# Hybrid trunk of FFN, HGRN, gMLP and memory attention, split-precision matmuls

A Trainium2 kernel in raw Bass, and a series of changes to it. Each change is traced through the code, then its result is given.

Every weight block is one unit of a lane: the sync engine loads it into `raw[:, j]`, ScalarE's `hi` rounds it into `w_hi[:, j]`, VectorE's `lo` writes the difference to `w_lo[:, j]`, and PE's `unit` accumulates three products into an `acc` bank. Four lanes form a quad, and `w_loaded`, `w_hi_ready`, `w_lo_ready` and `unit_done` count units through the pipeline. `raw` is allocated in a `with` block that closes early, and `w_lo` lies on its bytes, so `load` refills a lane only after `unit_done` shows that its previous unit has finished. Eight quads first produce keys and values, which gpsimd stores to DRAM scratch; the FFN, HGRN and gMLP phases follow. `acc_read` frees the `acc` banks, while the `mix` banks carry transposes, row statistics and mixing results.

## The inputs

The reference program's inputs, by name, type and shape:

~~~text
x: float32 [1, 512, 1024]
mem: float32 [1, 256, 1024]
mem_norm: float32 [1024]
lb_logits: float32 [3, 1024]
ffn1_norm: float32 [2, 1024]
ffn1_w_in: float32 [2, 1024, 5632]
ffn1_w_out: float32 [2, 2816, 1024]
mix_norm: float32 [2, 1024]
mem_w_kv: float32 [2, 1024, 2048]
hgrn_w_in: float32 [1, 1024, 5120]
hgrn_gnorm: float32 [1, 128]
hgrn_w_out: float32 [1, 2048, 1024]
gmlp_w_in: float32 [1, 1024, 5120]
gmlp_ln_g: float32 [1, 2048]
gmlp_ln_b: float32 [1, 2048]
gmlp_w_s: float32 [1, 8, 128, 128]
gmlp_b_s: float32 [1, 8, 128]
gmlp_w_out: float32 [1, 3072, 1024]
ffn2_norm: float32 [2, 1024]
ffn2_w_in: float32 [2, 1024, 5632]
ffn2_w_out: float32 [2, 2816, 1024]
final_norm: float32 [1024]
~~~

## The kernel

This version passes the check below. Parts that the changes do not touch are left out, as marked.

~~~python
from contextlib import ExitStack
import numpy as np
import concourse.bass as bass
from concourse import mybir
from concourse.alu_op_type import AluOpType as ALU
F32 = mybir.dt.float32
F32R = mybir.dt.float32r
I32 = mybir.dt.int32
ACT = mybir.ActivationFunctionType
AX_X = mybir.AxisListType.X
P = 128
EPS = 1e-6
D = 1024
DB = D // P
T = 512
MEM = 256
MB = MEM // P
FF = 2816
FB = FF // P
HEADS = 8
CHUNK = 64
NCH = T // CHUNK
TB = T // P
GW = 2048
GB = GW // P
GROUPS = 8
XH = 4
XSCALE = 256 ** -0.5
KU = 8
LANES = 4
VECTORS = (("mem_norm", DB), ("ffn1_norm", 2 * DB), ("mix_norm", 2 * DB), ("ffn2_norm", 2 * DB),
           ("final_norm", DB), ("lb_logits", 3 * DB), ("hgrn_gnorm", 1), ("gmlp_ln_g", GB), ("gmlp_ln_b", GB))
ROWS = {}
# ... lines 34 to 37 left out
NROWS = _at
# ... lines 39 to 42 left out
    def __init__(self, units, groups):
        self.q0, self.g0 = Phase.quad, Phase.group
        self.units, self.groups = units, groups
        Phase.quad += units // LANES
        Phase.group += groups
    @property
    def end_quad(self):
        return self.q0 + self.units // LANES
def hybrid_trunk(nc, a, out):
# ... lines 52 to 58 left out
    LAST_QUAD = Phase.quad
    def blocks_of(w):
        return w.rearrange("(kb p) c -> p kb c", p=P)
# ... lines 62 to 66 left out
    OUT_ROWS = {"ffn_out": [(0, 0, 8), (8, 8, 8), (16, 16, FB - 16)],
                "hgrn_out": [(8, 16, 8), (0, 0, 8)],
                "gmlp_out": [(16, 16, 8), (0, 0, 8), (8, 8, 8)]}
    GAINS = [ROWS["ffn1_norm"], ROWS["mix_norm"], ROWS["ffn2_norm"],
             ROWS["ffn1_norm"] + DB, ROWS["mix_norm"] + DB, ROWS["ffn2_norm"] + DB, ROWS["final_norm"]]
    k_scratch = nc.dram_tensor("k_scratch", (32, P, MEM), F32).ap()
    v_scratch = nc.dram_tensor("v_scratch", (32, P, MEM), F32).ap()
    with ExitStack() as ctx:
        def sb(name, shape, dt=F32):
            return ctx.enter_context(nc.sbuf_tensor(name, shape, dt))
        sems = {}
        def sem(name):
            if name not in sems:
                sems[name] = ctx.enter_context(nc.semaphore(name))
            return sems[name]
        x = sb("x", [P, DB, T])
        with nc.sbuf_tensor("raw", [P, LANES, KU, P], F32) as raw:
# ... lines 84 to 96 left out
        with nc.sbuf_tensor("h_hi", [P, DB, T], F32R) as h_hi, nc.sbuf_tensor("h_lo", [P, DB, T], F32R) as h_lo:
# ... lines 98 to 100 left out
        with nc.sbuf_tensor("act_hi", [P, 24, T], F32R) as act_hi, nc.sbuf_tensor("act_lo", [P, 24, T], F32R) as act_lo:
            pass
        work = sb("work", [P, 48, T])
        acc = [ctx.enter_context(nc.psum_tensor(f"acc{i}", [P, T], F32)) for i in range(LANES)]
        mix = [ctx.enter_context(nc.psum_tensor(f"mix{i}", [P, T], F32)) for i in range(4)]
# ... lines 106 to 113 left out
        def f32(ap):
            return ap.bitcast(F32)
        def loop(eng, lo, hi, body):
            if hi - lo == 1:
                body(lo)
            else:
                with eng.Fori(lo, hi) as it:
                    body(it)
        def stand_alone(eng):
            eng.sem_inc(sem("wait_passed"), 1)
        def ahead(q, j):
            return (q, j + 2) if j + 2 < LANES else (q + 1, j - 2)
        def blocks_ahead(kind, r, g):
            rows = OUT_ROWS[kind]
            return rows[(r + (g >= 2)) % len(rows)][2]
# ... lines 129 to 146 left out
            def load(self, pool):
                pool.wait_ge(unit_done, LANES * self.ph.q0)
                for j in range(LANES):
                    pool.wait_ge(sem(f"k_stored{j}"), 16 * 8)
                    pool.wait_ge(sem(f"kv_stored{j}"), 16 * 8)
                b = 16 * self.layer
                pool.dma_start(self.kT, k_scratch[b:b + DB].rearrange("b p m -> p b m")).then_inc(sem("kv_loaded"), 16)
                pool.dma_start(self.v.rearrange("p b mb c -> p b (mb c)"),
                               v_scratch[b + DB:b + 2 * DB].rearrange("b p m -> p b m")).then_inc(sem("kv_loaded"), 16)
# ... lines 156 to 248 left out
        class Hgrn:
# ... lines 250 to 307 left out
            def unit_of(self, h, j):
                return LANES * (self.ph.q0 + 2 + h) + j
# ... lines 310 to 423 left out
            def pool(self, pool, h, j, own, mixer, finish):
# ... lines 425 to 435 left out
                if j == 2 and own:
                    pool.wait_ge(sem("f_ready"), h + 1)
                    stand_alone(pool)
                    pool.tensor_scalar(self.k, tmp[:, 3, :], -1.0, 1.0, ALU.mult, ALU.add).then_inc(sem("k_ready"), 1)
                if j == 3 and own:
                    if mixer:
# ... lines 442 to 451 left out
        class Gmlp:
# ... lines 453 to 500 left out
            def v_vector(self, dve, it, j, first=False):
                c = LANES * it + j
                if not (first and j == 0):
                    b = (j - 1) % 2
                    dve.wait_ge(unit_done, LANES * (self.ph.q0 + 2) + c)
                    if not first or j == 3:
                        dve.wait_ge(sem("v_blk_turned"), c - 2)
                    dve.tensor_tensor(tmp[:, b, :], acc[(j - 1) % LANES][:], rstd[:], ALU.mult).then_inc(acc_read, 1)
            def v_stats(self, dve, it, j):
                if j >= 2:
# ... lines 511 to 514 left out
            def v_stats_end(self, dve):
# ... lines 516 to 519 left out
                dve.tensor_scalar(self.v_rstd.rearrange("p (n z) -> p n z", z=1), self.mean_var[:, :, 1:2], EPS, None,
                                  ALU.add).then_inc(sem("v_var"), 1)
                dve.wait_ge(sem("v_std"), 1)
                dve.reciprocal(self.v_rstd, self.v_rstd).then_inc(sem("v_rstd"), 1)
            def v_scalar(self, act, it, j, first=False):
                c = LANES * it + j
                if not (first and j < 2):
                    act.wait_ge(sem("v_blk_turned"), c - 1)
                    act.activation(work[:, c - 2, :], mix[(j - 2) % 2][:], ACT.Copy).then_inc(sem("v_stored"), 1)
                if not (first and j < 1):
                    act.wait_ge(acc_read, self.ph.g0 + 2 * XH + c)
                    b = (j - 1) % 2
                    act.activation(tmp[:, b, :], tmp[:, b, :], ACT.Gelu).then_inc(sem("v_gelu"), 1)
            def u_vector(self, dve, it, j):
# ... lines 534 to 537 left out
                else:
                    dve.wait_ge(sem("v_blk_turned"), GB)
                dve.tensor_tensor(tmp[:, j % 2, :], acc[j][:], rstd[:], ALU.mult).then_inc(acc_read, 1)
            def u_scalar(self, act, it, j):
                c = LANES * it + j
                act.wait_ge(acc_read, self.ph.g0 + 2 * XH + GB + c + 1)
                act.activation(work[:, 24 + c, :], tmp[:, j % 2, :], ACT.Gelu).then_inc(sem("u_ready"), 1)
# ... lines 545 to 563 left out
            def mix_vector(self, dve, bt, j):
# ... lines 565 to 569 left out
                dve.scalar_tensor_tensor(q_row[:], self.row_sums[:, g, :], vecs[:, bass.ds(ROWS["gmlp_ln_b"] + m, 1)],
                                         bs_all[:, g, :], ALU.mult, ALU.add).then_inc(sem("q_row_ready"), 1)
                dve.wait_ge(sem("q_row_ready"), m + 1)
                dve.wait_ge(sem("mixing_done"), m + 1)
                t = tmp[:, 4 + j % 2, :]
                dve.scalar_tensor_tensor(t.rearrange("p (n t) -> p n t", n=TB),
                                         mix[j % 2][:].rearrange("p (n t) -> p n t", n=TB),
                                         vecs[:, bass.ds(ROWS["gmlp_ln_g"] + m, 1)],
                                         q_row[:].rearrange("p (o t) -> p o t", o=1).to_broadcast([P, TB, P]),
                                         ALU.mult, ALU.add).then_inc(sem("mixed_ready"), 1)
            def rest_vector(self, dve, bt, j):
                m, t = LANES * bt + j, tmp[:, 4 + j % 2, :]
                dve.wait_ge(sem("mix_hi"), m + 1)
                dve.tensor_tensor(act_lo[:, m, :], t, f32(act_hi[:, m, :]), ALU.subtract).then_inc(sem("mix_lo"), 1)
# ... lines 584 to 589 left out
            def mix_scalar(self, act, bt, j):
                m = LANES * bt + j
                act.wait_ge(sem("mix_prod"), m + 1)
                act.activation(act_hi[:, m, :], tmp[:, 4 + j % 2, :], ACT.Copy).then_inc(sem("mix_hi"), 1)
        v_stats_sb = sb("v_stats_sb", [P, TB, 4, 6])
        in_phases = [i for i, (kind, _) in enumerate(phases) if kind.endswith("_in")]
# ... lines 596 to 603 left out
        def _(sp):
            for mb in range(MB):
                sp.dma_start(mem_raw[:, mb, :], a["mem"][0, mb * P:(mb + 1) * P, :]).then_inc(sem(f"mem_loaded{mb}"), 16)
            def load(q, j, src, nkb=KU, fresh=False):
                if not fresh:
                    sp.wait_ge(unit_done, LANES * q + j - 3)
                    stand_alone(sp)
                sp.dma_start(raw[:, j, 0:nkb, :], src).then_inc(w_loaded[j], 16)
            def cols(block):
                return bass.ds(block * P, P)
            for layer in range(2):
                def kv_body(it, fresh=False):
                    for j in range(LANES):
                        if fresh and j == 3:
                            sp.dma_start(x_raw, a["x"][0].rearrange("(tb p) c -> p tb c", p=P)).then_inc(sem("x_loaded"), 16)
                        load(4 * layer + it, j, kv_w[layer][:, :, cols(LANES * it + j)], fresh=fresh)
# ... lines 620 to 626 left out
                    def body(it):
                        for j in range(LANES):
                            load(ph.q0 + it, j, w[:, :, cols((j % 2) * FB + 2 * it + j // 2)])
# ... lines 630 to 632 left out
                    def body(it):
                        for j in range(LANES):
                            load(ph.q0 + it, j, w[:, :, cols(4 * DB + LANES * it + j)])
                    loop(sp, 0, 2, body)
                    def body(h):
                        for j in range(LANES):
                            load(ph.q0 + 2 + h, j, w[:, :, cols(DB * j + h)])
# ... lines 640 to 643 left out
                        def body(it):
                            for j in range(LANES):
                                load(ph.q0 + first_quad + it, j, w[:, :, cols(at + LANES * it + j)])
# ... lines 647 to 650 left out
                    def body(it):
                        for r, (w0, _, nkb) in enumerate(rows):
                            for g in range(LANES):
                                load(ph.q0 + len(rows) * it + r, g, w[:, w0:w0 + nkb, cols(LANES * it + g)], nkb)
# ... lines 655 to 657 left out
            for tb in range(TB):
                sp.wait_ge(sem("rows_by_vector" if tb % 2 == 0 else "rows_by_scalar"), tb // 2 + 1)
                sp.dma_start(out_v[:, tb, :], out_rows[:, tb, :]).then_inc(sem("stored"), 16)
            sp.wait_ge(sem("stored"), 16 * TB)
        @block.tensor
        def _(pe):
            pe.wait_ge(sem("consts"), 4)
            for mb in range(MB):
                pe.wait_ge(sem(f"mem_loaded{mb}"), 16)
                for kb in range(DB):
                    m = pe.transpose(mix[kb // 2][:, (kb % 2) * MEM + mb * P:(kb % 2) * MEM + (mb + 1) * P],
                                     mem_raw[:, mb, kb * P:(kb + 1) * P], ident[:])
                    if mb == MB - 1 and kb % 2:
                        m.then_inc(sem("mem_turned"), 1)
            pe.wait_ge(sem("gain_loaded"), 16)
            pe.transpose(acc[2][:, 0:DB], vec_rows[0:DB, :], ident[0:DB, 0:DB]).then_inc(sem("vecs_turned"), 1)
            def turn_vectors():
                pe.wait_ge(sem("mem_rstd_wide"), MB)
                for mb in range(MB):
                    pe.matmul(acc[3][:, mb * P:(mb + 1) * P], tmp[:, 5, mb * P:(mb + 1) * P], ident[:], start=True,
                              stop=True)
                pe.wait_ge(sem("rows_loaded"), 16 * (len(VECTORS) - 1))
                pe.transpose(acc[3][:, MEM:MEM + NROWS], vec_rows[0:NROWS, :],
                             ident[0:NROWS, 0:NROWS]).then_inc(sem("vecs_turned"), 1)
            def turn_x(u):
                if u == 0:
                    pe.wait_ge(sem("x_loaded"), 16)
                if u >= 2:
                    pe.wait_ge(sem("x_ready"), u - 1)
                for tb in range(TB):
                    m = pe.transpose(mix[2 + u % 2][:, tb * P:(tb + 1) * P], x_raw[:, tb, u * P:(u + 1) * P], ident[:])
                m.then_inc(sem("x_turned"), 1)
            def unit(q, j, operands, bank, start, stop, each=None):
                pe.wait_ge(w_lo_ready, LANES * q + j + 1)
                last = len(operands) - 1
                for i, (hi, lo) in enumerate(operands):
                    if each:
                        each(i)
                    pe.matmul(bank, w_hi[:, j, i, :], hi, start=(start and i == 0), stop=False)
                    pe.matmul(bank, w_hi[:, j, i, :], lo, start=False, stop=False)
                    m = pe.matmul(bank, w_lo[:, j, i, :], hi, start=False, stop=(stop and i == last))
                m.then_inc(unit_done, 1)
            mem_parts = [(mem_hi[:, k, :], mem_lo[:, k, :]) for k in range(DB)]
            def mem_block(k):
                pe.wait_ge(sem("mem_lo_ready"), k // 2 + 1)
            def kv_turn(q, j, first=False):
                n = LANES * q + j
                pe.wait_ge(acc_read, n + 1)
                if not (first and j < 2):
                    pe.wait_ge(sem("v_staged"), n - 1)
                for mb in range(MB):
                    m = pe.transpose(mix[j % 2][:, mb * P:(mb + 1) * P], tmp[:, j, mb * P:(mb + 1) * P], ident[:])
                m.then_inc(sem("kv_turned"), 1)
            def kv_body(it, first=False):
                for j in range(LANES):
                    if first and j == 2:
                        pe.wait_ge(sem("vecs_ready"), 1)
                    if first and j == 3:
                        pe.wait_ge(sem("vecs_ready"), 2)
                    if not first:
                        pe.wait_ge(acc_read, LANES * it + j - 3)
                    unit(it, j, mem_parts, acc[j][:, 0:MEM], True, True, mem_block if first and j == 0 else None)
                    if first and j == 1:
                        turn_vectors()
                    if j:
                        kv_turn(it, j - 1, first)
                    elif not first:
                        kv_turn(it - 1, 3)
                    if type(it) is int and it < 2:
                        turn_x(LANES * it + j)
            kv_body(0, first=True)
            kv_body(1)
            loop(pe, 2, 8, kv_body)
            kv_turn(7, 3)
            h_parts = [(h_hi[:, k, :], h_lo[:, k, :]) for k in range(DB)]
            def in_unit(ph, s, it, j, first=False):
                def each(i):
                    pe.wait_ge(h_lo_ready, DB * s + i + 1)
                pe.wait_ge(acc_read, ph.g0 + LANES * it + j - 3)
                unit(ph.q0 + it, j, h_parts, acc[j][:], True, True, each if first and j == 0 else None)
                if first and j == 0:
                    if s == 0:
                        pe.wait_ge(sem("v_staged"), 32)
                    pe.wait_ge(sq_sum_ready, DB * (s + 1))
                    pe.matmul(mix[3][:], ones[:], sq_sum, start=True, stop=True).then_inc(ss_done, 1)
            s = n_ffn = 0
            for i, (kind, ph) in enumerate(phases):
                if kind == "ffn_in":
                    def body(it, first=False):
                        for j in range(LANES):
                            in_unit(ph, s, it, j, first)
                    body(0, first=True)
                    loop(pe, 1, FB // 2, body)
                elif kind == "hgrn_in":
                    att, hg = mixes[i]
                    for u in range(12):
                        in_unit(ph, s, u // LANES, u % LANES, first=(u == 0))
                        att.tensor(pe, u)
                    def body(h, finish=True):
                        for j in range(LANES):
                            in_unit(ph, s, 2 + h, j)
                            hg.tensor(pe, h, j, finish)
                    body(1, finish=False)
                    loop(pe, 2, HEADS, body)
                elif kind == "gmlp_in":
                    att, gm = mixes[i]
                    for u in range(12):
                        in_unit(ph, s, u // LANES, u % LANES, first=(u == 0))
                        gm.setup_tensor(pe, u)
                        if u >= 8:
                            gm.v_tensor(pe, 0, u - 8, first=True)
                        att.tensor(pe, u)
                    def v_body(it):
                        for j in range(LANES):
                            in_unit(ph, s, 2 + it, j)
                            gm.v_tensor(pe, it, j)
# ... lines 774 to 778 left out
                    def u_body(it):
                        for j in range(LANES):
                            in_unit(ph, s, 6 + it, j)
                            gm.mix_tensor(pe, it - 1, j)
                    u_body(1)
                    loop(pe, 2, 4, u_body)
                else:
                    rows = OUT_ROWS[kind]
                    def body(it, beside=None):
                        for r, (_, a0, nkb) in enumerate(rows):
                            parts = [(act_hi[:, a0 + k, :], act_lo[:, a0 + k, :]) for k in range(nkb)]
                            for g in range(LANES):
                                def each(k):
                                    if kind == "ffn_out":
                                        pe.wait_ge(act_lo_ready, FB * n_ffn + a0 + k + 1)
                                    elif a0 == 16:
                                        pe.wait_ge(sem("o_mem_lo"), 2 * XH * (n_ffn // 2 + 1))
                                    elif kind == "hgrn_out":
                                        pe.wait_ge(sem("o_lo"), k + 1)
                                    else:
                                        pe.wait_ge(sem("mix_lo"), a0 + k + 1)
                                if r == 0:
                                    pe.wait_ge(acc_read, ph.g0 + LANES * it + g - 3)
                                unit(ph.q0 + len(rows) * it + r, g, parts, acc[g][:], r == 0, r == len(rows) - 1,
                                     each if g == 0 and (beside is not None or kind == "ffn_out") else None)
                                if beside and r == 0:
                                    beside(g)
                                if s == len(in_phases) and r == len(rows) - 1:
                                    turn_out(it, g)
# ... lines 808 to 839 left out
        def _(dve):
            def lo(q, j, nkb=KU):
                dve.wait_ge(w_hi_ready, LANES * q + j + 1)
                dve.tensor_tensor(w_lo[:, j, 0:nkb], raw[:, j, 0:nkb], f32(w_hi[:, j, 0:nkb]), ALU.subtract).then_inc(w_lo_ready, 1)
            dve.wait_ge(sem("vecs_turned"), 1)
            dve.tensor_copy(vecs[:, 0:DB], acc[2][:, 0:DB]).then_inc(sem("vecs_ready"), 1)
            dve.wait_ge(sem("vecs_ready"), 1)
            def mem_rest(n):
                pr = slice(2 * n, 2 * n + 2)
                dve.wait_ge(sem("mem_hi_ready"), n + 1)
                dve.tensor_tensor(mem_lo[:, pr, :], mem_g[:, pr, :], f32(mem_hi[:, pr, :]),
                                  ALU.subtract).then_inc(sem("mem_lo_ready"), 1)
            for kb in range(DB):
                dve.wait_ge(sem("mem_turned"), kb // 2 + 1)
                g = ROWS["mem_norm"] + kb
                dve.tensor_scalar(mem_g[:, kb, :], mix[kb // 2][:, (kb % 2) * MEM:(kb % 2 + 1) * MEM], vecs[:, g:g + 1],
                                  None, ALU.mult).then_inc(sem("mem_gained"), 1)
                if kb == 3:
                    lo(0, 0)
# ... lines 859 to 863 left out
            dve.wait_ge(sem("mem_squared"), MB)
            dve.tensor_scalar(mss, mss, 1.0 / D, EPS, ALU.mult, ALU.add).then_inc(sem("mem_var"), 1)
            dve.wait_ge(sem("mem_std"), 1)
            dve.reciprocal(mss, mss).then_inc(sem("mem_rstd"), 1)
# ... lines 868 to 872 left out
            dve.wait_ge(sem("vecs_turned"), 2)
            dve.tensor_copy(rstd[:, 0:MEM], acc[3][:, 0:MEM]).then_inc(sem("mem_rstd_ready"), 1)
            dve.tensor_copy(vecs[:], acc[3][:, MEM:MEM + NROWS]).then_inc(sem("vecs_ready"), 1)
            dve.wait_ge(sem("mem_rstd_ready"), 1)
            def take_x(u):
                dve.wait_ge(sem("x_turned"), u + 1)
                dve.tensor_copy(x[:, u, :], mix[2 + u % 2][:]).then_inc(sem("x_ready"), 1)
            def lower_bounds():
# ... lines 881 to 888 left out
                dve.wait_ge(sem("lb_exp"), 1)
                dve.tensor_tensor(top, e[0], e[1], ALU.add).then_inc(sem("lb_step"), 1)
                dve.wait_ge(sem("lb_step"), 3)
                dve.tensor_tensor(top, top, e[2], ALU.add).then_inc(sem("lb_step"), 1)
                dve.wait_ge(sem("lb_step"), 4)
                dve.reciprocal(top, top).then_inc(sem("lb_step"), 1)
                dve.wait_ge(sem("lb_step"), 5)
                dve.tensor_tensor(small[:, 24:32], e[0], top, ALU.mult).then_inc(sem("lb_step"), 1)
                dve.wait_ge(sem("lb_step"), 6)
                dve.tensor_scalar(small[:, 32:40], small[:, 24:32], -1.0, 1.0, ALU.mult, ALU.add).then_inc(sem("lb_step"), 1)
                dve.wait_ge(sem("lb_step"), 7)
            def gained(s, m_, t):
                g = GAINS[s] + m_
                dve.tensor_scalar(t, x[:, m_, :], vecs[:, bass.ds(g, 1)], None, ALU.mult).then_inc(xg_ready, 1)
            def h_rest(s, m_, t):
                dve.wait_ge(h_hi_ready, DB * s + m_ + 1)
                dve.tensor_tensor(h_lo[:, m_, :], t, f32(h_hi[:, m_, :]), ALU.subtract).then_inc(h_lo_ready, 1)
            def kv_body(it, first=False):
                def take(j):
                    dve.wait_ge(unit_done, LANES * it + j + 1)
                    if not first:
                        dve.wait_ge(sem(f"k_stored{j}"), 16 * it)
                        dve.wait_ge(sem("kv_turned"), LANES * it + j - 3)
                    dve.tensor_tensor(tmp[:, j, 0:MEM], acc[j][:, 0:MEM], rstd[:, 0:MEM], ALU.mult).then_inc(acc_read, 1)
                    if type(it) is int and it < 2:
                        take_x(LANES * it + j)
                for j in range(LANES):
                    if first and j == 1:
                        lo(0, 3)
                    if j:
                        take(j - 1)
                    if j == 1:
                        dve.wait_ge(sem("x_ready"), it + 1)
                        gained(0, it, tmp[:, 4, :])
                    if j == 2:
                        h_rest(0, it, tmp[:, 4, :])
                    if not (first and j < 2):
                        lo(*ahead(it, j))
                take(3)
# ... lines 928 to 931 left out
            def norm_stats(s):
                dve.wait_ge(ss_done, s + 1)
                dve.tensor_scalar(rstd[:], mix[3][:], 1.0 / D, EPS, ALU.mult, ALU.add).then_inc(var_ready, 1)
                dve.wait_ge(std_ready, s + 1)
                dve.reciprocal(rstd[:], rstd[:]).then_inc(rstd_ready, 1)
                dve.wait_ge(rstd_ready, s + 1)
            s = n_ffn = 0
            for i, (kind, ph) in enumerate(phases):
                if kind == "ffn_in":
                    if i == 0:
                        for j in range(LANES):
                            dve.wait_ge(sem(f"k_stored{j}"), 16 * 8)
                            dve.wait_ge(sem(f"kv_stored{j}"), 16 * 8)
                    def body(it, first=False):
                        f0 = FB * n_ffn + 2 * it
                        def gate(j):
                            dve.wait_ge(unit_done, LANES * (ph.q0 + it) + j + 1)
                            dve.tensor_tensor(tmp[:, j, :], acc[j][:], rstd[:], ALU.mult).then_inc(acc_read, 1)
                        def up(j):
                            gate(j)
                            dve.wait_ge(acc_read, ph.g0 + LANES * it + j + 1)
                            dve.wait_ge(silu_done, f0 + j // 2 + 1)
                            dve.tensor_tensor(tmp[:, j, :], tmp[:, j, :], tmp[:, j - 1, :], ALU.mult).then_inc(prod_done, 1)
                        def rest(j):
                            f = 2 * it + j // 2
                            dve.wait_ge(act_hi_ready, f0 + j // 2 + 1)
                            dve.tensor_tensor(act_lo[:, f, :], tmp[:, j, :], f32(act_hi[:, f, :]),
                                              ALU.subtract).then_inc(act_lo_ready, 1)
                        lo(ph.q0 + it, 2)
                        if first:
                            norm_stats(s)
                        gate(0)
                        lo(ph.q0 + it, 3)
                        up(1)
                        lo(ph.q0 + it + 1, 0)
                        rest(1)
                        gate(2)
                        lo(ph.q0 + it + 1, 1)
                        up(3)
                        rest(3)
                    body(0, first=True)
                    loop(dve, 1, FB // 2, body)
                elif kind == "hgrn_in":
                    att, hg = mixes[i]
                    for u in range(12):
                        if u == 1:
                            norm_stats(s)
                        att.vector(dve, u)
                        if u >= 8:
                            hg.vector(dve, 0, u - 8, True, False, False)
                        lo(*ahead(ph.q0 + u // LANES, u % LANES))
                    def body(h, finish=True):
                        for j in range(LANES):
                            hg.vector(dve, h, j, True, True, finish)
                            lo(*ahead(ph.q0 + 2 + h, j))
                    body(1, finish=False)
                    loop(dve, 2, HEADS, body)
# ... lines 989 to 998 left out
                    def v_body(it):
                        for j in range(LANES):
                            gm.v_vector(dve, it, j)
                            gm.v_stats(dve, it, j)
                            lo(*ahead(ph.q0 + 2 + it, j))
# ... lines 1004 to 1029 left out
                else:
# ... lines 1031 to 1034 left out
                    final = s == len(in_phases)
                    def body(it, beside=None, last=False):
                        def take(g):
                            m_, t = LANES * it + g, tmp[:, 4 + g % 2, :]
                            dve.wait_ge(unit_done, LANES * (ph.q0 + nr * it + nr - 1) + g + 1)
                            dve.scalar_tensor_tensor(x[:, m_, :], acc[g][:], scale, x[:, m_, :], ALU.mult,
                                                     ALU.add).then_inc(acc_read, 1)
                            dve.wait_ge(acc_read, ph.g0 + m_ + 1)
                            if final and m_ >= 2:
                                dve.wait_ge(sem("out_turned"), m_ - 1)
                            gained(s, m_, t)
                            if not final:
                                h_rest(s, m_, t)
                        for r in range(nr):
                            for g in range(LANES):
                                if beside:
                                    beside(LANES * r + g)
                                if r == nr - 1 and g:
                                    take(g - 1)
                                if not (last and r == nr - 1 and g >= 2):
                                    lo(*ahead(ph.q0 + nr * it + r, g), blocks_ahead(kind, r, g))
                        take(3)
                    if kind == "hgrn_out":
                        hg = mixes[i - 1][1]
                        def beside(u):
                            if u < LANES:
                                hg.vector(dve, HEADS, u, False, True, True)
                            if u == LANES:
                                hg.vector(dve, HEADS + 1, 0, False, False, True)
# ... lines 1064 to 1087 left out
            dve.wait_ge(ss_done, s + 1)
            dve.tensor_scalar(fin, acc[0][:, 0:TB], 1.0 / D, EPS, ALU.mult, ALU.add).then_inc(var_ready, 1)
            dve.wait_ge(std_ready, s + 1)
            dve.reciprocal(fin, fin).then_inc(rstd_ready, 1)
# ... lines 1092 to 1097 left out
        def _(act):
            act.dma_start(vec_rows[0:DB, :], a["mem_norm"].rearrange("(r c) -> r c", c=P)).then_inc(sem("gain_loaded"), 16)
            act.preload_act_table(ACT.Sqrt)
            def hi(q, j, nkb=KU):
                act.wait_ge(w_loaded[j], 16 * (q + 1))
                act.activation(w_hi[:, j, 0:nkb], raw[:, j, 0:nkb], ACT.Copy).then_inc(w_hi_ready, 1)
            hi(0, 0)
            for n in range(DB // 2):
                pr = slice(2 * n, 2 * n + 2)
                act.wait_ge(sem("mem_gained"), 2 * n + 2)
                act.activation(mem_hi[:, pr, :], mem_g[:, pr, :], ACT.Copy).then_inc(sem("mem_hi_ready"), 1)
            hi(0, 1)
            for mb in range(MB):
# ... lines 1111 to 1116 left out
            def h_top(s, m_, t):
                act.wait_ge(xg_ready, DB * s + m_ + 1)
                act.activation(h_hi[:, m_, :], t, ACT.Copy).then_inc(h_hi_ready, 1)
            def kv_body(it, first=False):
                def take(q, j, first):
                    act.wait_ge(sem("kv_turned"), LANES * q + j + 1)
                    if not first:
                        act.wait_ge(sem(f"kv_stored{j}"), 16 * q)
                    act.activation(tmp[:, j, MEM:2 * MEM], mix[j % 2][:, 0:MEM], ACT.Copy).then_inc(sem("v_staged"), 1)
                for j in range(LANES):
                    if first and j == 1:
                        hi(0, 3)
                    if j == 1:
                        h_top(0, it, tmp[:, 4, :])
                        if not first:
                            take(it - 1, 3, type(it) is int and it == 1)
                    if j >= 2:
                        take(it, j - 2, first)
                    if not (first and j == 1):
                        hi(*ahead(it, j))
                take(it, 2, first)
            kv_body(0, first=True)
            kv_body(1)
            act.wait_ge(sem("lb_shifted"), 3)
            act.activation(small[:, 72:96], small[:, 72:96], ACT.Exp).then_inc(sem("lb_exp"), 1)
            loop(act, 2, 8, kv_body)
            act.wait_ge(sem("kv_turned"), 32)
            act.wait_ge(sem("kv_stored3"), 16 * 7)
            act.activation(tmp[:, 3, MEM:2 * MEM], mix[1][:, 0:MEM], ACT.Copy).then_inc(sem("v_staged"), 1)
            def root(s):
                act.wait_ge(var_ready, s + 1)
                act.activation(rstd[:], rstd[:], ACT.Sqrt).then_inc(std_ready, 1)
            s = n_ffn = 0
            for i, (kind, ph) in enumerate(phases):
                if kind == "ffn_in":
                    def body(it, first=False):
                        f0 = FB * n_ffn + 2 * it
                        def silu(j):
                            act.wait_ge(acc_read, ph.g0 + LANES * it + j + 1)
                            act.activation(tmp[:, j, :], tmp[:, j, :], ACT.Silu).then_inc(silu_done, 1)
                        def top(j):
                            act.wait_ge(prod_done, f0 + j // 2 + 1)
                            act.activation(act_hi[:, 2 * it + j // 2, :], tmp[:, j, :], ACT.Copy).then_inc(act_hi_ready, 1)
                        hi(ph.q0 + it, 2)
                        if first:
                            root(s)
                        silu(0)
                        hi(ph.q0 + it, 3)
                        top(1)
                        hi(ph.q0 + it + 1, 0)
                        silu(2)
                        hi(ph.q0 + it + 1, 1)
                        top(3)
                    body(0, first=True)
                    loop(act, 1, FB // 2, body)
                elif kind == "hgrn_in":
                    att, hg = mixes[i]
                    for u in range(12):
                        if u == 1:
                            root(s)
                            act.preload_act_table_set("natural_log_exp_and_others")
                        att.scalar(act, u)
                        if u >= 8:
                            hg.scalar(act, 0, u - 8, True, False, False)
                        hi(*ahead(ph.q0 + u // LANES, u % LANES))
                    def body(h, finish=True):
                        for j in range(LANES):
                            hg.scalar(act, h, j, True, True, finish)
                            hi(*ahead(ph.q0 + 2 + h, j))
                    body(1, finish=False)
                    loop(act, 2, HEADS, body)
                elif kind == "gmlp_in":
                    att, gm = mixes[i]
                    for u in range(12):
# ... lines 1191 to 1196 left out
                    def v_body(it):
                        for j in range(LANES):
                            gm.v_scalar(act, it, j)
                            hi(*ahead(ph.q0 + 2 + it, j))
                    loop(act, 1, 4, v_body)
                    for j in range(LANES):
                        if j == 0:
                            gm.v_scalar(act, 4, 0)
                        else:
                            if j == 1:
                                act.wait_ge(sem("v_blk_turned"), GB)
                                act.activation(work[:, GB - 1, :], mix[1][:], ACT.Copy).then_inc(sem("v_stored"), 1)
                            gm.u_scalar(act, 0, j - 1)
                        hi(*ahead(ph.q0 + 6, j))
# ... lines 1211 to 1226 left out
                else:
                    nr = len(OUT_ROWS[kind])
                    s += 1
                    final = s == len(in_phases)
                    def body(it, beside=None, last=False):
                        def take(g):
                            m_, t = LANES * it + g, tmp[:, 4 + g % 2, :]
                            if not final:
                                h_top(s, m_, t)
                            else:
                                act.wait_ge(sem("out_turned"), m_ + 1)
                                act.activation(out_rows[:, :, m_ * P:(m_ + 1) * P],
                                               mix[g][:].rearrange("p (tb c) -> p tb c", tb=TB),
                                               ACT.Copy).then_inc(sem("out_staged"), 1)
                        for r in range(nr):
                            for g in range(LANES):
                                if beside:
                                    beside(LANES * r + g)
                                late = 2 if final else 1
                                if r == nr - 1 and g >= late:
                                    take(g - late)
                                if not (last and r == nr - 1 and g >= 2):
                                    hi(*ahead(ph.q0 + nr * it + r, g), blocks_ahead(kind, r, g))
                        if final:
                            take(2)
                        take(3)
                    if kind == "hgrn_out":
                        hg = mixes[i - 1][1]
                        def beside(u):
                            if u < LANES:
                                hg.scalar(act, HEADS, u, False, True, True)
                            if u == LANES:
                                hg.scalar(act, HEADS + 1, 0, False, False, True)
# ... lines 1260 to 1282 left out
            for tb in (1, 3):
                act.activation(out_rows[:, tb, :], out_rows[:, tb, :], ACT.Copy,
                               scale=fin[:, tb:tb + 1]).then_inc(sem("rows_by_scalar"), 1)
        @block.gpsimd
        def _(pool):
# ... lines 1288 to 1294 left out
            for name, n in VECTORS[1:]:
                v = a[name]
                flat = v if len(v.shape) == 1 else v.rearrange("l c -> (l c)")
                pool.dma_start(vec_rows[at:at + n, :], flat.rearrange("(r c) -> r c", c=P)).then_inc(sem("rows_loaded"), 16)
                at += n
            mask, restart = pair[:, 0, :].bitcast(I32), pair[:, 1, :]
# ... lines 1301 to 1312 left out
            def squares(s, m_, source, count):
                pool.wait_ge(source, count)
                if not (type(m_) is int and m_ == 0 and s == 0):
                    pool.wait_ge(sq_sum_ready, DB * s + m_)
                pool.tensor_tensor(sq_one, x[:, m_, :], x[:, m_, :], ALU.mult).then_inc(sq_ready, 1)
                pool.wait_ge(sq_ready, DB * s + m_ + 1)
                pool.tensor_tensor(sq_sum, sq_sum, sq_one, ALU.add).then_inc(sq_sum_ready, 1)
            def store_k(q, j):
                pool.wait_ge(acc_read, LANES * q + j + 1)
                stand_alone(pool)
                pool.dma_start(k_scratch[LANES * q + j], tmp[:, j, 0:MEM]).then_inc(sem(f"k_stored{j}"), 16)
            def store_v(q, j):
                pool.wait_ge(sem("v_staged"), LANES * q + j + 1)
                stand_alone(pool)
                pool.dma_start(v_scratch[LANES * q + j], tmp[:, j, MEM:2 * MEM]).then_inc(sem(f"kv_stored{j}"), 16)
            def kv_body(it, first=False):
                for j in range(LANES):
                    if j == 3:
                        squares(0, it, sem("x_ready"), it + 1)
                    if j == 0:
                        if not first:
                            store_v(it - 1, 3)
                    store_k(it, j)
                    if j:
                        store_v(it, j - 1)
            kv_body(0, first=True)
            loop(pool, 1, 8, kv_body)
            store_v(7, 3)
            s = 0
            for i, (kind, ph) in enumerate(phases):
                if kind == "hgrn_in":
                    att, hg = mixes[i]
                    att.load(pool)
                    pool.memset(hg.a_m, 0.0).then_inc(sem("masks"), 1)
                    for j in range(LANES):
                        hg.pool(pool, 0, j, True, False, False)
                    def body(h, finish=True):
                        for j in range(LANES):
                            hg.pool(pool, h, j, True, True, finish)
                    body(1, finish=False)
                    loop(pool, 2, HEADS, body)
                    for j in range(LANES):
                        hg.pool(pool, HEADS, j, False, True, True)
                    hg.pool(pool, HEADS + 1, 0, False, False, True)
                elif kind == "gmlp_in":
                    att, gm = mixes[i]
                    att.load(pool)
                    def body(bt):
                        for j in range(LANES):
                            gm.mix_pool(pool, bt, j)
                    loop(pool, 0, 4, body)
                elif not kind.endswith("_in"):
                    if kind == "hgrn_out":
                        mixes[in_phases[4]][1].setup_pool(pool)
                    s += 1
                    pool.wait_ge(ss_done, s)
                    pool.wait_ge(sem("sq_zeroed"), s - 1) if s > 1 else None
                    if kind == "gmlp_out":
                        pool.wait_ge(sem("mix_lo"), GB)
                    pool.memset(sq_sum, 0.0).then_inc(sem("sq_zeroed"), 1)
                    pool.wait_ge(sem("sq_zeroed"), s)
                    def body(it):
                        for g in range(LANES):
                            m_ = LANES * it + g
                            squares(s, m_, acc_read, ph.g0 + m_ + 1)
                    loop(pool, 0, 2, body)
_INS = ["x", "mem", "mem_norm", "lb_logits", "ffn1_norm", "ffn1_w_in", "ffn1_w_out", "mix_norm", "mem_w_kv",
        "hgrn_w_in", "hgrn_gnorm", "hgrn_w_out", "gmlp_w_in", "gmlp_ln_g", "gmlp_ln_b", "gmlp_w_s", "gmlp_b_s",
        "gmlp_w_out", "ffn2_norm", "ffn2_w_in", "ffn2_w_out", "final_norm"]
_OUTS = [((1, T, D), "float32")]
def kernel(**inputs):
# ... lines 1384 to 1387 left out
    for name in _INS:
        arr = np.ascontiguousarray(inputs[name])
        arrays[f"in_{name}_dram"] = arr
        args[name] = nc.dram_tensor(f"in_{name}_dram", arr.shape, mybir.dt.from_np(arr.dtype),
                                    kind="ExternalInput").ap()
    outs = []
    for i, (shape, dtype) in enumerate(_OUTS):
        dt = mybir.dt.from_np(np.dtype(dtype))
        outs.append(nc.dram_tensor(f"out_{i}_dram", shape, dt, kind="ExternalOutput").ap())
# ... lines 1397 to 1400 left out
~~~

## The check

Each version is built for the chip and then run in the instruction-level simulator with its race detector on. The run must end, and the outputs must be finite and agree with the reference within bounds. A version can fail by a data race (a PSUM bank conflict among them), a semaphore race, a deadlock, NaN or inf, wrong values, a read of memory that it has not written, or a refusal by the build. The simulator fills memory that was never written with NaN and refuses most reads of bytes that still belong to an earlier tile.

## Change 1, to the kernel above

~~~diff
--- before.py
+++ after.py
@@ -957,7 +957,7 @@
                             dve.wait_ge(act_hi_ready, f0 + j // 2 + 1)
                             dve.tensor_tensor(act_lo[:, f, :], tmp[:, j, :], f32(act_hi[:, f, :]),
                                               ALU.subtract).then_inc(act_lo_ready, 1)
-                        lo(ph.q0 + it, 2)
+                        dve.sem_inc(w_lo_ready, 2)
                         if first:
                             norm_stats(s)
                         gate(0)
~~~

In the vector engine's `ffn_in` body the call `lo(ph.q0 + it, 2)` is replaced by `dve.sem_inc(w_lo_ready, 2)`, while `lo(ph.q0 + it, 3)` stays. Two things are to be checked: whether `w_lo[:, 2]` holds `raw` minus `w_hi` of the current block when `unit` multiplies by it, and whether `w_lo_ready` reaches `LANES * q + j + 1` only once that unit's low part is written.

`ahead(7, 2)` and `ahead(7, 3)` are (8, 0) and (8, 1), so the first `ffn_in` body starts at quad 8 with `w_lo_ready` at 34. Its first vector instruction is now an increment that touches no tensor. Nothing in quad 8 writes `w_lo[:, 2]`, so it does not hold `raw` minus `w_hi` of that block.

The increment takes 34 to 36, and `unit` for lane 2 waits for `LANES * q + j + 1` = 35. `lo(8, 2)` would have waited for `w_hi_ready` at 35 first; the increment waits for nothing from ScalarE. PE's latest tie to ScalarE is `pe.wait_ge(sem("v_staged"), 32)`, the staging copy that stands before `hi(8, 2)` in ScalarE's program.

So PE's first matmul of lane 2 reads `w_hi[:, 2]` with no order against `hi(8, 2)` writing it: a data race. The missing low part is a second fault, met later because `unit` multiplies twice by `w_hi` before it uses `w_lo`. The count also gains five per quad instead of four.

Verdict: it fails with a data race.

Result: the version failed with a data race.

~~~text
RaceCondition: Single-core race (core 0)
READ(w_hi) without proper synchronization with prior op WRITE(w_hi) which is Activation instruction #84, but this READ is only synchronized with Activation instructions through #83.
Prior Instruction I-10187 : ACT Activation wait:S[w_loaded2]>=144 out=[dt.float32r@w_hi_set+2048:[[4096, 128], [1, 1024]]] in=[dt.float32@raw_set+2048:[[4096, 128], [1, 1024]], 0, 1, 0] func=ActivationFunctionType.Copy  update:S[w_hi_ready]++1
Current Instruction I-1966 :  PE Matmult wait:S[w_lo_ready]>=35 out=[dt.float32@acc2_set:[[512, 128], [1, 512]]] in=[dt.float32r@h_hi_set:[[4096, 128], [1, 512]], dt.float32r@w_hi_set+2048:[[4096, 128], [1, 128]]] start_tensor_calc=True stop_tensor_calc=False tile_size=(128, 128) tile_position=(0, 0) 
~~~

## Change 2, to the kernel above

~~~diff
--- before.py
+++ after.py
@@ -687,8 +687,10 @@
                 for tb in range(TB):
                     m = pe.transpose(mix[2 + u % 2][:, tb * P:(tb + 1) * P], x_raw[:, tb, u * P:(u + 1) * P], ident[:])
                 m.then_inc(sem("x_turned"), 1)
-            def unit(q, j, operands, bank, start, stop, each=None):
+            def unit(q, j, operands, bank, start, stop, each=None, flipped=None):
                 pe.wait_ge(w_lo_ready, LANES * q + j + 1)
+                if flipped is not None:
+                    pe.wait_ge(sem(f"w_flipped{j}"), flipped)
                 last = len(operands) - 1
                 for i, (hi, lo) in enumerate(operands):
                     if each:
@@ -730,11 +732,11 @@
             loop(pe, 2, 8, kv_body)
             kv_turn(7, 3)
             h_parts = [(h_hi[:, k, :], h_lo[:, k, :]) for k in range(DB)]
-            def in_unit(ph, s, it, j, first=False):
+            def in_unit(ph, s, it, j, first=False, flipped=None):
                 def each(i):
                     pe.wait_ge(h_lo_ready, DB * s + i + 1)
                 pe.wait_ge(acc_read, ph.g0 + LANES * it + j - 3)
-                unit(ph.q0 + it, j, h_parts, acc[j][:], True, True, each if first and j == 0 else None)
+                unit(ph.q0 + it, j, h_parts, acc[j][:], True, True, each if first and j == 0 else None, flipped)
                 if first and j == 0:
                     if s == 0:
                         pe.wait_ge(sem("v_staged"), 32)
@@ -745,7 +747,7 @@
                 if kind == "ffn_in":
                     def body(it, first=False):
                         for j in range(LANES):
-                            in_unit(ph, s, it, j, first)
+                            in_unit(ph, s, it, j, first, (FB // 2) * n_ffn + it + 1 if j >= 2 else None)
                     body(0, first=True)
                     loop(pe, 1, FB // 2, body)
                 elif kind == "hgrn_in":
@@ -957,11 +959,10 @@
                             dve.wait_ge(act_hi_ready, f0 + j // 2 + 1)
                             dve.tensor_tensor(act_lo[:, f, :], tmp[:, j, :], f32(act_hi[:, f, :]),
                                               ALU.subtract).then_inc(act_lo_ready, 1)
-                        lo(ph.q0 + it, 2)
+                        dve.sem_inc(w_lo_ready, 2)
                         if first:
                             norm_stats(s)
                         gate(0)
-                        lo(ph.q0 + it, 3)
                         up(1)
                         lo(ph.q0 + it + 1, 0)
                         rest(1)
@@ -1157,12 +1158,20 @@
                         def top(j):
                             act.wait_ge(prod_done, f0 + j // 2 + 1)
                             act.activation(act_hi[:, 2 * it + j // 2, :], tmp[:, j, :], ACT.Copy).then_inc(act_hi_ready, 1)
-                        hi(ph.q0 + it, 2)
+                        def minus_hi(j):
+                            act.wait_ge(w_loaded[j], 16 * (ph.q0 + it + 1))
+                            act.activation(w_hi[:, j], raw[:, j], ACT.Copy, scale=-1.0).then_inc(w_hi_ready, 1)
+                        def flip(j):
+                            act.wait_ge(sem(f"w_rest_summed{j}"), 16 * ((FB // 2) * n_ffn + it + 1))
+                            act.activation(w_hi[:, j], f32(w_hi[:, j]), ACT.Copy, scale=-1.0).then_inc(sem(f"w_flipped{j}"), 1)
+                        minus_hi(2)
                         if first:
                             root(s)
                         silu(0)
-                        hi(ph.q0 + it, 3)
+                        minus_hi(3)
+                        flip(2)
                         top(1)
+                        flip(3)
                         hi(ph.q0 + it + 1, 0)
                         silu(2)
                         hi(ph.q0 + it + 1, 1)
@@ -1340,7 +1349,14 @@
             store_v(7, 3)
             s = 0
             for i, (kind, ph) in enumerate(phases):
-                if kind == "hgrn_in":
+                if kind == "ffn_in":
+                    def body(it):
+                        for j in (2, 3):
+                            pool.wait_ge(w_hi_ready, LANES * (ph.q0 + it) + j + 1)
+                            stand_alone(pool)
+                            pool.dma_start(raw[:, j], f32(w_hi[:, j]), accum_op=ALU.add).then_inc(sem(f"w_rest_summed{j}"), 16)
+                    loop(pool, 0, FB // 2, body)
+                elif kind == "hgrn_in":
                     att, hg = mixes[i]
                     att.load(pool)
                     pool.memset(hg.a_m, 0.0).then_inc(sem("masks"), 1)
~~~

For lanes 2 and 3 of `ffn_in`, ScalarE writes a negated `w_hi`, a gpsimd DMA accumulates it into `raw`, and ScalarE flips `w_hi` back, replacing the two `lo` calls. Two things are to be checked: whether the bytes `unit` reads as `w_lo[:, j]` are those the accumulation into `raw[:, j]` leaves, and whether `unit` reads `w_hi[:, j]` only after that iteration's `w_flipped{j}`.

In quad 8, lane 2, `load` fills `raw[:, 2]` and the DMA `pool.dma_start(raw[:, j], f32(w_hi[:, j]), accum_op=ALU.add)` writes `raw[:, 2]` again. With both `lo` calls gone, no instruction of the body writes lanes 2 and 3 under the name `w_lo`. `raw` comes from a `with` block that closes before `h_hi` is allocated, and `load` refills a lane only at `unit_done` `LANES * q + j - 3`, after the last matmul on that lane of `w_lo`: the two names share bytes. The last writer of these bytes is `raw`, so they still belong to `raw`.

`in_unit` passes `flipped` on, and PE waits for `w_flipped2` at 1. `flip(2)` follows 16 counts of `w_rest_summed2`, and that DMA follows `minus_hi(2)` through `w_hi_ready` at 35, so `w_hi` is read in order.

The third matmul of `unit` then reads `w_lo[:, 2, 0, :]` and is refused as a read of bytes that belong to `raw`. Only the simulator's ownership rule is broken; on a chip the bytes would hold the difference.

Verdict: it reads memory that it has not written, or goes out of bounds.

Result: the version read memory that it had not written, or went out of bounds.

~~~text
RuntimeError: Attempt to read data for sbuf tensor w_lo (id: 8) accessed memory that's potentially conflicting with
  - raw (line 83, 
~~~

## Change 3, to the kernel above

~~~diff
--- before.py
+++ after.py
@@ -687,8 +687,10 @@
                 for tb in range(TB):
                     m = pe.transpose(mix[2 + u % 2][:, tb * P:(tb + 1) * P], x_raw[:, tb, u * P:(u + 1) * P], ident[:])
                 m.then_inc(sem("x_turned"), 1)
-            def unit(q, j, operands, bank, start, stop, each=None):
+            def unit(q, j, operands, bank, start, stop, each=None, flipped=None):
                 pe.wait_ge(w_lo_ready, LANES * q + j + 1)
+                if flipped is not None:
+                    pe.wait_ge(sem(f"w_flipped{j}"), flipped)
                 last = len(operands) - 1
                 for i, (hi, lo) in enumerate(operands):
                     if each:
@@ -730,7 +732,7 @@
             loop(pe, 2, 8, kv_body)
             kv_turn(7, 3)
             h_parts = [(h_hi[:, k, :], h_lo[:, k, :]) for k in range(DB)]
-            def in_unit(ph, s, it, j, first=False):
+            def in_unit(ph, s, it, j, first=False, flipped=None):
                 def each(i):
                     pe.wait_ge(h_lo_ready, DB * s + i + 1)
                 pe.wait_ge(acc_read, ph.g0 + LANES * it + j - 3)
@@ -745,7 +747,7 @@
                 if kind == "ffn_in":
                     def body(it, first=False):
                         for j in range(LANES):
-                            in_unit(ph, s, it, j, first)
+                            in_unit(ph, s, it, j, first, (FB // 2) * n_ffn + it + 1 if j >= 2 else None)
                     body(0, first=True)
                     loop(pe, 1, FB // 2, body)
                 elif kind == "hgrn_in":
@@ -957,11 +959,10 @@
                             dve.wait_ge(act_hi_ready, f0 + j // 2 + 1)
                             dve.tensor_tensor(act_lo[:, f, :], tmp[:, j, :], f32(act_hi[:, f, :]),
                                               ALU.subtract).then_inc(act_lo_ready, 1)
-                        lo(ph.q0 + it, 2)
+                        dve.sem_inc(w_lo_ready, 2)
                         if first:
                             norm_stats(s)
                         gate(0)
-                        lo(ph.q0 + it, 3)
                         up(1)
                         lo(ph.q0 + it + 1, 0)
                         rest(1)
@@ -1157,12 +1158,20 @@
                         def top(j):
                             act.wait_ge(prod_done, f0 + j // 2 + 1)
                             act.activation(act_hi[:, 2 * it + j // 2, :], tmp[:, j, :], ACT.Copy).then_inc(act_hi_ready, 1)
-                        hi(ph.q0 + it, 2)
+                        def minus_hi(j):
+                            act.wait_ge(w_loaded[j], 16 * (ph.q0 + it + 1))
+                            act.activation(w_hi[:, j], raw[:, j], ACT.Copy, scale=-1.0).then_inc(w_hi_ready, 1)
+                        def flip(j):
+                            act.wait_ge(sem(f"w_rest_summed{j}"), 16 * ((FB // 2) * n_ffn + it + 1))
+                            act.activation(w_hi[:, j], f32(w_hi[:, j]), ACT.Copy, scale=-1.0).then_inc(sem(f"w_flipped{j}"), 1)
+                        minus_hi(2)
                         if first:
                             root(s)
                         silu(0)
-                        hi(ph.q0 + it, 3)
+                        minus_hi(3)
+                        flip(2)
                         top(1)
+                        flip(3)
                         hi(ph.q0 + it + 1, 0)
                         silu(2)
                         hi(ph.q0 + it + 1, 1)
@@ -1340,7 +1349,14 @@
             store_v(7, 3)
             s = 0
             for i, (kind, ph) in enumerate(phases):
-                if kind == "hgrn_in":
+                if kind == "ffn_in":
+                    def body(it):
+                        for j in (2, 3):
+                            pool.wait_ge(w_hi_ready, LANES * (ph.q0 + it) + j + 1)
+                            stand_alone(pool)
+                            pool.dma_start(raw[:, j], f32(w_hi[:, j]), accum_op=ALU.add).then_inc(sem(f"w_rest_summed{j}"), 16)
+                    loop(pool, 0, FB // 2, body)
+                elif kind == "hgrn_in":
                     att, hg = mixes[i]
                     att.load(pool)
                     pool.memset(hg.a_m, 0.0).then_inc(sem("masks"), 1)
~~~

For `ffn_in` lanes 2 and 3, negated `w_hi`, an accumulating DMA into `raw` and a flip replace `lo`; `unit` and `in_unit` gain a `flipped` parameter. Two things are to be checked: whether the matmuls of those lanes are ordered after the DMA and after `flip` of the same iteration, and whether the bytes read as `w_lo[:, j]` hold the block minus its high part.

`in_unit` accepts `flipped`, but its call is still `unit(ph.q0 + it, j, h_parts, acc[j][:], True, True, each if first and j == 0 else None)`: seven arguments. `flipped` stays `None` inside `unit`, and no wait on `w_flipped{j}` is emitted. What remains for lane 2 of quad 8 is `w_lo_ready` at 35. The `lo` calls up to (8, 1) leave it at 34, and `dve.sem_inc(w_lo_ready, 2)` makes it 36 without waiting for `w_hi_ready`.

On ScalarE `minus_hi(2)` writes `w_hi[:, 2]`. PE's last tie to ScalarE is `v_staged` at 32, whose copy stands before `minus_hi(2)`; the `acc_read` wait of lane 2, `ph.g0 - 1`, concerns a group of the earlier phase. The first matmul therefore reads `w_hi[:, 2]` unordered against that write: a data race.

The bytes of `w_lo[:, 2]` are a second fault. In quad 8 they are written only as `raw`, by `load` and the DMA, so the simulator could refuse them. `unit` first reads `w_lo` in its third matmul, so the race is met first.

Verdict: it fails with a data race.

Result: the version failed with a data race.

~~~text
RaceCondition: Single-core race (core 0)
READ(w_hi) without proper synchronization with prior op WRITE(w_hi) which is Activation instruction #84, but this READ is only synchronized with Activation instructions through #83.
Prior Instruction I-10171 : ACT Activation wait:S[w_loaded2]>=144 out=[dt.float32r@w_hi_set+2048:[[4096, 128], [1, 1024]]] in=[dt.float32@raw_set+2048:[[4096, 128], [1, 1024]], 0, -1, 0] func=ActivationFunctionType.Copy  update:S[w_hi_ready]++1
Current Instruction I-1966 :  PE Matmult wait:S[w_lo_ready]>=35 out=[dt.float32@acc2_set:[[512, 128], [1, 512]]] in=[dt.float32r@h_hi_set:[[4096, 128], [1, 512]], dt.float32r@w_hi_set+2048:[[4096, 128], [1, 128]]] start_tensor_calc=True stop_tensor_calc=False tile_size=(128, 128) tile_position=(0, 0) 
~~~

## Change 4, to the kernel above

~~~diff
--- before.py
+++ after.py
@@ -733,11 +733,11 @@
             def in_unit(ph, s, it, j, first=False):
                 def each(i):
                     pe.wait_ge(h_lo_ready, DB * s + i + 1)
+                if first and s == 0:
+                    pe.wait_ge(sem("v_staged"), 4 * LANES - 3 + j)
                 pe.wait_ge(acc_read, ph.g0 + LANES * it + j - 3)
                 unit(ph.q0 + it, j, h_parts, acc[j][:], True, True, each if first and j == 0 else None)
                 if first and j == 0:
-                    if s == 0:
-                        pe.wait_ge(sem("v_staged"), 32)
                     pe.wait_ge(sq_sum_ready, DB * (s + 1))
                     pe.matmul(mix[3][:], ones[:], sq_sum, start=True, stop=True).then_inc(ss_done, 1)
             s = n_ffn = 0
~~~

In the first phase's first units, `in_unit` now waits for `v_staged` at `4 * LANES - 3 + j` before its `acc_read` wait, instead of at 32 before the `ones` matmul. Two things are to be checked: whether PE's next write to `mix[1]` still follows ScalarE's last staging copy from it, and whether the matmul into `mix[3]` follows every earlier read of that bank.

`kv_turn(7, 3)` transposes into `mix[1]`, and ScalarE's copy from it raises `v_staged` to 32. The new waits ask for 13 to 16, while `kv_turn(7, 3)` has already waited for 30, so they neither block nor order anything. The order comes by another route: `store_v(7, 3)` waits for `v_staged` at 32, VectorE opens `ffn_in` with `kv_stored3` at 128, and only then runs `lo(8, 2)`, which PE's lane 2 needs as `w_lo_ready` 35. Until that unit PE writes `acc[0]`, `mix[3]` and `acc[1]`, and the rest of `ffn_in` writes only `acc` banks. A later write to `mix[1]` follows the copy.

`mix[3]` was read by VectorE for the `mem` transposes and by `take_x` for odd `u`. The former precede `mem_lo_ready` at 4, which unit (0, 0) awaited. The `ones` matmul waits for `sq_sum_ready` at 8; the eighth `squares` waits for `x_ready` at 8, so `take_x(7)` has finished. Staging reads only `mix[0]` and `mix[1]`, each a full 2 KiB bank apart from `mix[3]`, so no read is overtaken.

Verdict: it passes the check.

Result: the version passed the check.
